# A change to a kernel

A Trainium2 kernel in raw Bass. Each change is traced through the code before it is run; then its result is given, and at the end why.

## The inputs

From the reference program:

~~~python
D_MODEL = 1024
BATCH = 1
SEQ = 256
DEPTH = 2
HEAD_DIM = 64
ATT_HEADS = D_MODEL // HEAD_DIM
ATT_WIDTH = ATT_HEADS * HEAD_DIM
ROT_DIM = HEAD_DIM // 4
ROPE_THETA = 500000.0
DILATED_PATTERNS = ((128, 1), (512, 4), (2048, 16))
MAX_REACH = 2048
Q_BLOCK = 128
SSM_WIDTH = D_MODEL // 2
SSM_GROUP = 16
SSM_GROUPS = SSM_WIDTH // SSM_GROUP
SSM_STATE = 64
POOL_WIDTH = 2 * D_MODEL
POOL_WINDOWS = (2, 4, 8, 16)
POOL_GROUP = POOL_WIDTH // len(POOL_WINDOWS)
EVEN_IN = 4 * ATT_WIDTH + 2 * SSM_WIDTH
EVEN_OUT = ATT_WIDTH + SSM_WIDTH
ODD_IN = 2 * POOL_WIDTH
N_EVEN = (DEPTH + 1) // 2
N_ODD = DEPTH // 2
RMS_EPS = 1e-6
RET_HEAD_DIM = 128
RET_WIDTH = D_MODEL // 2
RET_HEADS = RET_WIDTH // RET_HEAD_DIM
HGRN_HEAD_DIM = 128
HGRN_WIDTH = D_MODEL - RET_WIDTH
HGRN_HEADS = HGRN_WIDTH // HGRN_HEAD_DIM
MIX_WIDTH = RET_WIDTH + HGRN_WIDTH
IN_WIDTHS = [RET_WIDTH] * 4 + [HGRN_WIDTH] * 5
IN_COLS = sum(IN_WIDTHS)
RET_CHUNK = 128
HGRN_CHUNK = 64
ROPE_BASE = 10000.0
def setup_inputs(seed=0):
    out = dict(first_inputs(seed))
    for name, value in second_inputs(seed + 1).items():
        if name != "x":
            out[name + "_2"] = value
    return out
def setup_inputs(seed=0):
    import zlib
    import numpy as np
    out = dict(_drawn_inputs(seed))
    spreads = {}
    factors = {'ssm_a_re': 8.0,
     'ssm_glu_b': 5.917,
     'norm1_g_2': 2.822,
     'ret_norm_g_2': 6.363,
     'hgrn_norm_g_2': 6.573,
     'lower_bounds_2': 8.0,
     'norm2_g_2': 4.292,
     'final_norm_g_2': 2.832}
    for name, (base, spread) in spreads.items():
        noise = np.random.default_rng([zlib.crc32(name.encode()), seed]).standard_normal(out[name].shape)
        drawn = base * np.exp(spread * noise) if base else spread * noise
        out[name] = __import__('jax').numpy.asarray(drawn.astype(out[name].dtype))
    for name, factor in factors.items():
        out[name] = (out[name] * factor).astype(out[name].dtype)
    return out
~~~

## The kernel

This version passes the check below. Parts that the changes do not touch are left out, as marked.

~~~python
from contextlib import ExitStack
import math
import numpy as np
import concourse.bass as bass
from concourse import mybir
F32 = mybir.dt.float32
F32R = mybir.dt.float32r
U8 = mybir.dt.uint8
ALU = mybir.AluOpType
ACT = mybir.ActivationFunctionType
X = mybir.AxisListType.X
P = 128
S = 256
D = 1024
NT = S // P
DC = D // P
HEADS, HD = 16, 64
# ... lines 18 to 21 left out
SB = S // SL
WINDOWS = (2, 4, 8, 16)
POOL_W = 2048
RH, RD = 4, 128
LEVELS = 8
NE, CAP, FF = 16, 32, 1024
# ... lines 28 to 47 left out
for _name, _n in [("ident", P), ("attmask", 3 * P), ("rope_c", NT * 8), ("rope_s", NT * 8), ("block_start", SB), ("not_first", SB), ("none", 3 * 32),
                  ("rot_c", NT * 64), ("rot_s", NT * 64), ("slots", CAP), ("quarter", 1), ("round", 1), ("unround", 1)]:
# ... lines 50 to 52 left out
def constants():
    con = np.zeros((P, NCON), np.float32)
    put = lambda name, a: con.__setitem__((slice(None), slice(*CON[name])), np.asarray(a, np.float32).reshape(P, -1))
    put("ident", np.eye(P))
# ... lines 57 to 76 left out
    put("slots", np.broadcast_to(np.arange(1, CAP + 1), (P, CAP)))
# ... lines 78 to 93 left out
SSM_STEPS = {1: "U", 2: "G0 G1 G2 G3", 3: "G4 G5 G6 G7", 4: "V0 V1", 5: "T0 T1", 6: "T2 T3", 9: "Y0 V2", 10: "V3", 11: "Y1",
             13: "Y2", 14: "Y3", 16: "R"}
HEAD_STEPS = {8: (0, 1, 2, 2, 3), 9: (3, 4, 5, 7, 8), 10: (8, 9, 10, 12, 13), 11: (13, 14, 15, 17, 18)}
# ... lines 97 to 107 left out
def build(nc, a, out):
    with ExitStack() as ctx:
        def sb(name, shape, dt=F32):
            return ctx.enter_context(nc.sbuf_tensor(name, shape, dt))
        def sem(name):
            return ctx.enter_context(nc.semaphore(name))
        WORK = 17920
        shared = [("ring", [P, RING, SLOT]), ("xs", [P, NT, D]), ("xT", [P, DC, S]), ("work", [P, WORK])]
        with ExitStack() as names:
            ring, xs, xT, work = [names.enter_context(nc.sbuf_tensor(n, shape, F32)) for n, shape in shared]
        ring_r, xs_r, xT_r, work_r = [sb(n + "_parts", shape, F32R) for n, shape in shared]
# ... lines 119 to 125 left out
        DP = [ctx.enter_context(nc.psum_tensor(f"dense{i}", [P, 2, 512], F32)) for i in range(2)]
        WB = [ctx.enter_context(nc.psum_tensor(f"bank{i}", [P, 512], F32)) for i in range(4)]
# ... lines 128 to 133 left out
        ident = cn("ident")
        def area(at, pattern, **sizes):
# ... lines 136 to 138 left out
            assert at + n <= WORK, (at, n)
            return work[:, at:at + n].rearrange(pattern, **sizes)
# ... lines 141 to 149 left out
        B_AT, C_AT = 10240, 2048
# ... lines 151 to 176 left out
        nmax = area(15872, "p (h i) -> p h i", h=HEADS, i=NT)
        esum = area(15904, "p (h i) -> p h i", h=HEADS, i=NT)
        erec = area(15936, "p (h i) -> p h i", h=HEADS, i=NT)
        att = xs
        x0_lo = work_r[:, 0:2048].rearrange("p (c i s) -> p c i s", c=DC, i=NT)
        x0_hi = work_r[:, 2048:4096].rearrange("p (c s) -> p c s", c=DC)
        m0_lo = work_r[:, 0:2048].rearrange("p (c s) -> p c s", c=DC)
        m0_hi = x0_hi
# ... lines 185 to 189 left out
        part = lambda at: work_r[:, at:at + 4096].rearrange("p (c s) -> p c s", c=16)
        mix_hi, mix_lo = part(8192), part(13824)
        g_hi, g_lo = part(0), part(4096)
        x_lo = xs_r[:].rearrange("p i (c s) -> p c i s", c=DC)
# ... lines 194 to 241 left out
        units = []
        def by_columns(w, rows, lo, n):
            return w[0:rows, lo:lo + n].rearrange("(k p) n -> p k n", p=P), rows // P, n
        def by_rows(w, k0, nk):
            return w[k0 * P:(k0 + nk) * P, :].rearrange("(k p) n -> p k n", p=P), nk, w.shape[1]
        wi = a["even_w_in"][0]
        for lo in (4096, 0, 512, 1024, 1536, 2048, 2560, 4608, None, 3072, 3584):
            units.append(by_columns(a["ssm_glu_w"][0], SSM_W, 0, 512) if lo is None else by_columns(wi, D, lo, 512))
        for k0 in (8, 0, 4):
            units.append(by_rows(a["even_w_out"][0], k0, 4))
        for n in range(8):
            units.append(by_columns(a["odd_w_in"][0], D, 512 * n, 512))
        for g in range(4):
            units.append(by_columns(a["pool_w"][0][g], 512, 0, 512))
        for k in range(4):
            units.append(by_rows(a["odd_w_out"][0], 4 * k, 4))
        FIRST2, OUT2, MOE = [], [], []
        for l in range(2):
            FIRST2.append(len(units))
            for lo in (3584, 2048, 2560, 3072, 0, 512, 1024, 4096, 1536):
                units.append(by_columns(a["w_in_2"][l], D, lo, 512))
            OUT2.append(len(units))
            for k in (1, 0):
                units.append(by_rows(a["w_out_2"][l], 4 * k, 4))
            MOE.append(len(units))
            units += [None] * (6 * NE)
        landed = [sem(f"landed{i}") for i in range(RING + EXTRA)]
        unit_done = sem("unit_done")
        WHOLE = (FIRST2[1],)
        SPLIT = [u for u in range(9, len(units)) if units[u] and u not in WHOLE]
        user, place, high_place, slot_no, count_in, loads = [], [], [], [], [], [0] * (RING + EXTRA)
        for u in range(len(units)):
            extra = [(u - m) % WHEEL - 2 for m in MOE if 0 <= u - m < 6 * NE and 2 <= (u - m) % WHEEL < 2 + EXTRA]
            two = u in SPLIT and 2 * units[u][1] * units[u][2] > SLOT
# ... lines 276 to 288 left out
        def slot_of(u, parts=None):
            _, k, n = units[u]
            of = lambda mem, t, at=0: mem[:, t % RING, at:at + k * n].rearrange("p (k n) -> p k n", k=k)
            if not parts:
                return of(ring, place[u])
            return of(ring_r, high_place[u], SLOT // 2 if high_place[u] == place[u] else 0), of(ring_r, place[u])
# ... lines 295 to 297 left out
        lo_done = sem("lo_done")
# ... lines 299 to 304 left out
        g_lo_done = sem("g_lo_done")
# ... lines 306 to 314 left out
        tile0_ps = sem("tile0_ps")
# ... lines 316 to 318 left out
        dense_out = sem("dense_out")
        eps_set = sem("eps_set")
        gated = sem("gated")
# ... lines 322 to 350 left out
        sc_max = sem("sc_max")
        sc_exp = sem("sc_exp")
        et_ps = sem("et_ps")
        et_sb = sem("et_sb")
        o_sb = sem("o_sb")
        at_ps = sem("at_ps")
        at_sb = sem("at_sb")
# ... lines 358 to 408 left out
        def _(sp):
# ... lines 410 to 413 left out
            def load(u):
                src, k, n = units[u]
                if place[u] >= RING:
                    sp.wait_ge(unit_done, free_at(place[u]))
                sp.dma_start(slot_of(u), src).then_inc(landed[place[u] % RING], 16)
            for u in range(FIRST2[0]):
                load(u)
            for l in range(2):
# ... lines 422 to 425 left out
                def load_moe(e, j, turn=None):
                    u = MOE[l] + j
                    s = slot_no[u]
                    if turn is not None:
                        sp.wait_ge(unit_done, turn * (6 * TURN_E) + (u - WHEEL + 1))
                    elif j >= WHEEL:
                        sp.wait_ge(unit_done, u - WHEEL + 1)
                    elif s >= RING:
                        sp.wait_ge(gm_sb, 4 * (l + 1))
                    else:
                        sp.wait_ge(unit_done, free_at(place[u]))
# ... lines 437 to 456 left out
        def _(gp):
# ... lines 458 to 479 left out
            for w, t in enumerate((q_tok, k_tok)):
                gp.wait_ge(dense_out, 3 + 2 * w)
                hv = t.rearrange("p i (h c) -> p i h c", c=HD)
                for i in range(NT):
                    x1, x2 = hv[:, i, :, 0:8], hv[:, i, :, 8:16]
                    cc = cn("rope_c").rearrange("p (i c) -> p i c", i=NT)[:, i:i + 1, :].to_broadcast([P, HEADS, 8])
                    ss = cn("rope_s").rearrange("p (i c) -> p i c", i=NT)[:, i:i + 1, :].to_broadcast([P, HEADS, 8])
# ... lines 487 to 494 left out
            def high_part(u):
                gp.wait_ge(landed[slot_no[u]], 16 * count_in[u])
                gp.wait_ge(unit_done, free_at(high_place[u]))
                g.tensor_copy(slot_of(u, True)[0], slot_of(u)).then_inc(pool_hi_done, 1)
# ... lines 499 to 507 left out
            gp.wait_ge(pv_done, HEADS)
# ... lines 509 to 513 left out
            for l in range(2):
                for w, t in enumerate((rq_tok, rk_tok)):
                    gp.wait_ge(dense_out, 26 + 11 * l + 7 + w)
# ... lines 517 to 541 left out
        def _(act):
# ... lines 543 to 553 left out
            def norm_between(last, k):
                load_sqrt()
                for i in range(NT):
                    if i == 0:
                        act.wait_ge(tile0_ps, k)
                    else:
                        act.wait_ge(unit_done, last + 1)
                    rms(i, DP[i][:].rearrange("p a b -> p (a b)"))
                    act.wait_ge(x_ready, 2 * (k - 1) + i + 1)
                    rms(i, x[:, i, :])
            def tok_out(u, dst, lo, scale=1.0, d=None):
                act.wait_ge(unit_done, u + 1)
                s.activation(dst[:, :, lo:lo + 512], DP[u % 2 if d is None else d][:], ACT.Copy, scale=scale).then_inc(dense_out, 1)
            def t_out(u, dst, c0, func=ACT.Copy, d=None):
                act.wait_ge(unit_done, u + 1)
                s.activation(dst[:, c0:c0 + 4, :], DP[u % 2 if d is None else d][:].rearrange("p b (c s) -> p (b c) s", c=2),
                             func).then_inc(dense_out, 1)
# ... lines 571 to 596 left out
            def bpow_transposed(k):
                act.wait_ge(bt_ps, k + 1)
                both = bass.AP(tensor=cs.tensor, offset=B_AT + 2 * k * P, ap=[[WORK, P], [2048, 2], [P, 2], [1, P]])
                s.activation(both, WB[2 + k % 2][:].rearrange("p (f t n) -> p f t n", f=2, t=2), ACT.Copy).then_inc(bt_sb, 1)
# ... lines 601 to 608 left out
            def exps(h):
                act.wait_ge(sc_max, 2 * h + 2)
# ... lines 611 to 614 left out
            def high_part(u):
                act.wait_ge(landed[place[u] % RING], 16 * count_in[u])
                if high_place[u] > place[u]:
                    act.wait_ge(unit_done, free_at(high_place[u]))
                s.activation(slot_of(u, True)[0], slot_of(u), ACT.Copy).then_inc(hi_done, 1)
            act.wait_ge(unit_done, 1)
            s.activation(u_steps, DP[0][:].rearrange("p z (c b i) -> p (z c) i b", c=2, i=SL), ACT.Copy).then_inc(dense_out, 1)
# ... lines 622 to 646 left out
            for h in range(HEAD_STEPS[8][-1] - 1):
                exps(h)
            act.wait_ge(unit_done, 9)
            for c in range(4):
                s.activation(sg[:, c, :], DP[0][:, c // 2, (c % 2) * S:(c % 2 + 1) * S], ACT.Sigmoid,
                             bias=vc("glu_b", c)).then_inc(dense_out, 1)
            for n in (9, 10):
                for h in range(HEAD_STEPS[n - 1][-1] - 1, min(HEAD_STEPS[n][-1] - 1, HEADS)):
                    exps(h)
                t_out(n, gaT, 4 * (n - 9), ACT.Silu)
            for h in range(HEAD_STEPS[10][-1] - 1, HEADS):
# ... lines 658 to 672 left out
            for g, more in enumerate(((24, 25), (26,), (27,), ())):
                for u in more:
                    high_part(u)
                act.wait_ge(gated, 4 * (g + 1))
                s.activation(g_hi[:, 4 * g:4 * g + 4, :], gT[:, 4 * g:4 * g + 4, :], ACT.Copy).then_inc(g_hi_done, 1)
# ... lines 678 to 684 left out
            for l in range(2):
# ... lines 686 to 691 left out
                for d in range(2):
                    high_part(u + 4 + d)
                    act.wait_ge(unit_done, u + d + 3)
                    z = DP[d][:].rearrange("p b (c s) -> p (b c) s", c=2)
                    s.activation(decays[:, 1 - d], z, ACT.Sigmoid).then_inc(dense_out, 1)
                    s.activation(k2[:, d], z, ACT.Sigmoid, scale=-1.0).then_inc(dense_out, 1)
# ... lines 698 to 749 left out
                with act.Fori(0, NE) as e:
                    act.wait_ge(unit_done, e * 6 + (MOE[l] + 4))
# ... lines 752 to 761 left out
        def _(dve):
# ... lines 763 to 774 left out
            def gain_out(i, name, low=None):
                for half in range(2):
# ... lines 777 to 779 left out
                    if low is not None:
                        c = slice(4 * half, 4 * half + 4)
                        full = xs[:].rearrange("p i (c s) -> p c i s", c=DC)[:, c, i, :]
                        hi = xT_r[:, c, i * P:(i + 1) * P]
# ... lines 784 to 789 left out
            def norm_between(k, name):
                dve.wait_ge(row_in, 16 * k)
                for i in range(NT):
                    inverse(i)
                    stt(xs[:, i, :], DP[i][:].rearrange("p b n -> p (b n)"), rstd[:, i:i + 1], row[:], ALU.mult,
                        ALU.mult).then_inc(dense_out, 1)
                    dve.wait_ge(dense_out, {1: 14, 2: 24}[k] + i + 1)
# ... lines 797 to 799 left out
                    gain_out(i, name, x_lo if k == 1 else x_lo2)
# ... lines 801 to 836 left out
            pair = lambda at: bass.AP(tensor=cs.tensor, offset=at, ap=[[WORK, P], [2048, 2], [P, SSM_TILES], [1, 32]])
# ... lines 838 to 876 left out
            for t in range(SSM_TILES):
                dve.wait_ge(within_ps, t // 4 + 1)
                stt(within[t], ident, skip[:, 4 * (t % 4) + t // 4:4 * (t % 4) + t // 4 + 1], WB[2 + t // 4 % 2][:, P * (t % 4):P * (t % 4) + P], ALU.mult,
# ... lines 880 to 906 left out
            def spread_heads(hb):
                dve.wait_ge(pv_done, 4 * hb + 4)
                own.link(v.reciprocal(erec[:, 4 * hb:4 * hb + 4, :], esum[:, 4 * hb:4 * hb + 4, :]))
                for i in range(NT):
                    src = WB[3][:].rearrange("p (h i n) -> p i h n", h=4, i=NT)[:, i]
                    rec = erec[:, 4 * hb:4 * hb + 4, i:i + 1].to_broadcast([P, 4, HD])
                    tt(att[:, i, 256 * hb:256 * hb + 256].rearrange("p (h n) -> p h n", h=4), src, rec,
                       ALU.mult).then_inc(o_sb, 1)
            def low_part(u, quarter=None):
# ... lines 916 to 919 left out
                hi, lo = slot_of(u, True)
                if quarter is None:
                    tt(lo, slot_of(u), hi.bitcast(F32), ALU.subtract).then_inc(lo_done, 1)
                    return
                k = slice(units[u][1] * quarter // 4, units[u][1] * (quarter + 1) // 4)
                tt(lo[:, k], slot_of(u)[:, k], hi[:, k].bitcast(F32), ALU.subtract).then_inc(lo_done, 1)
# ... lines 926 to 928 left out
            for h in range(HEADS + 1):
                if h < HEADS:
# ... lines 931 to 933 left out
                    v.tensor_tensor_reduce(esc[h % 2][:, 0, :], WB[h % 2][:, 0:P], am[:, 0:P], -1.0, -MASKED,
                                           ALU.add, ALU.min, nmax[:, h, 0:1]).then_inc(sc_max, 1)
                    v.tensor_tensor_reduce(esc[h % 2][:, 1:3, :].rearrange("p k n -> p (k n)"), WB[h % 2][:, P:3 * P],
                                           am[:, P:3 * P], -1.0, -MASKED, ALU.add, ALU.min,
                                           nmax[:, h, 1:2]).then_inc(sc_max, 1)
                if h >= 1:
# ... lines 940 to 942 left out
                    v.tensor_copy(escT[(h - 1) % 2].rearrange("p k n -> p (k n)"),
                                  WB[2][:, 0:3 * P]).then_inc(et_sb, 1)
                if h >= 5 and (h - 5) % 4 == 0:
                    spread_heads((h - 5) // 4)
                if h == 5:
                    dve.wait_ge(dense_out, 12)
# ... lines 949 to 953 left out
            for b in range(4):
                dve.wait_ge(at_ps, b + 1)
                both = slice(2 * b, 2 * b + 2)
                own.link(tt(mT0[:, both, :], WB[b][:].rearrange("p (c s) -> p c s", c=2), gaT[:, both, :], ALU.mult))
                own.link(v.tensor_copy(m0_hi[:, both, :], mT0[:, both, :]))
                tt(m0_lo[:, both, :], mT0[:, both, :], m0_hi[:, both, :].bitcast(F32), ALU.subtract).then_inc(at_sb, 1)
# ... lines 960 to 973 left out
            for g, more in enumerate(((24, 25), (), (26,), ())):
                for u in more:
                    low_part(u)
                dve.wait_ge(unit_done, 23 + g)
                d = DP[g % 2]
                for c in range(4):
                    ins = stt(gT[:, 4 * g + c, :], d[:, c // 2, (c % 2) * S:(c % 2 + 1) * S], vc("pscale", 4 * g + c),
                              gT[:, 4 * g + c, :], ALU.mult, ALU.mult).then_inc(gated, 1)
                dve.wait_ge(g_hi_done, g + 1)
                c = slice(4 * g, 4 * g + 4)
                tt(g_lo[:, c, :], gT[:, c, :], g_hi[:, c, :].bitcast(F32), ALU.subtract).then_inc(g_lo_done, 1)
# ... lines 985 to 989 left out
            for l in range(2):
# ... lines 991 to 994 left out
                for d in range(2):
                    dve.wait_ge(dense_out, DO + 4 + 2 * d)
# ... lines 997 to 1020 left out
                view = lambda at, dims: bass.AP(tensor=q2.tensor, offset=at, ap=[[WORK, P]] + dims)
                def operands(n):
# ... lines 1023 to 1025 left out
                    both = [[RH * S + half, 2], [2 * half, nb], [1, half]]
                    return (view(Q2_AT, both), view(D0 + 1, [[M - 1, 2], [2, nb], [0, half]]),
                            view(K2_AT, both), view(D0 + M + 1, [[-(M + 1), 2], [2, nb], [0, half]]))
# ... lines 1029 to 1068 left out
                def merge(k):
                    gain, gate = ((f"ret_{l}", rgT), (f"hgrn_{l}", hgT))[k]
                    for b in range(2):
                        dve.wait_ge(gm_ps, 4 * l + 2 * (1 - k) + b + 1)
                        both = slice(4 * k + 2 * b, 4 * k + 2 * b + 2)
# ... lines 1074 to 1077 left out
                        own.link(v.tensor_copy(m_hi[:, both, :], mT[:, both, :]))
                        tt(m_lo[:, both, :], mT[:, both, :], m_hi[:, both, :].bitcast(F32), ALU.subtract).then_inc(gm_sb, 1)
                dve.wait_ge(dense_out, DO + 10)
# ... lines 1081 to 1087 left out
                dve.wait_ge(dense_out, DO + 11)
                merge(0)
                for i in range(NT):
                    if i == 0:
                        dve.wait_ge(tile0_ps, 3 + l)
                    else:
                        dve.wait_ge(unit_done, MOE[l])
                    tt(x[:, i, :], x[:, i, :], DP[i][:].rearrange("p b n -> p (b n)"), ALU.add).then_inc(x_ready, 1)
# ... lines 1096 to 1127 left out
                def expert_out(e):
                    dve.wait_ge(unit_done, e * 6 + (MOE[l] + 6))
                    v.tensor_copy(ye, WB[3][:, 0:256]).then_inc(ye_sb, 1)
                def choose(e, first=False):
                    if not first:
                        dve.wait_ge(wsel_sb, e * 2 + 2 * NE * l)
                    tt(csel, slot[:, :, bass.ds(e, 1)].to_broadcast([P, NT, CAP]),
                       cn("slots").unsqueeze(1).to_broadcast([P, NT, CAP]), ALU.is_equal).then_inc(csel_sb, 1)
# ... lines 1136 to 1153 left out
                for i in range(NT):
                    for b in range(2):
                        tt(x[:, i, 512 * b:512 * b + 512].rearrange("p (r n) -> p r n", r=2),
                           x[:, i, 512 * b:512 * b + 512].rearrange("p (r n) -> p r n", r=2),
                           DP[b][:, :, 256 * i:256 * i + 256], ALU.add).then_inc(x_ready, 1)
# ... lines 1159 to 1169 left out
        def _(pe):
            mm, tr = nc.tensor.matmul, nc.tensor.transpose
            def arrived(u):
                if u in SPLIT:
                    pe.wait_ge(lo_done, vector_lows(u))
                else:
                    pe.wait_ge(landed[place[u] % RING], 16 * count_in[u])
            def ahead(slots, n):
                if n < len(slots):
                    for step in slots[n]:
                        step()
            def products(o, x_parts, y_parts, start, stop):
                mm(o, x_parts[0], y_parts[0], start=start, stop=False)
                mm(o, x_parts[0], y_parts[1], start=False, stop=False)
                return mm(o, x_parts[1], y_parts[0], start=False, stop=stop)
            def token_unit(u, act_T, d, slots=()):
                w = slot_of(u, u in SPLIT)
                nk = units[u][1]
                arrived(u)
                for i in range(NT):
                    for k in range(nk):
                        if k % (nk // 2) == 0:
                            ahead(slots, 2 * i + k // (nk // 2))
                        if u in SPLIT:
                            last = products(d[:, i, :], [t[:, k, i * P:(i + 1) * P] for t in act_T[:1]] +
                                            [act_T[1][:, k, i, :]], [t[:, k, :] for t in w], k == 0, k == nk - 1)
                        else:
                            last = mm(d[:, i, :], act_T[:, k, i, :], w[:, k, :], start=k == 0, stop=k == nk - 1)
                last.then_inc(unit_done, 1)
            def t_unit(u, act_T, d, slots=()):
                w = slot_of(u, u in SPLIT)
                nk = units[u][1]
                arrived(u)
                for c in range(4):
                    ahead(slots, c)
                    for k in range(nk):
                        if u in SPLIT:
                            last = products(d[:, c // 2, (c % 2) * S:(c % 2 + 1) * S].rearrange("p (i s) -> p i s", i=NT),
                                            [t[:, k, c * P:(c + 1) * P] for t in w],
                                            [act_T[0][:, k, :].rearrange("p (i s) -> p i s", i=NT), act_T[1][:, k]],
                                            k == 0, k == nk - 1)
                            continue
                        last = mm(d[:, c // 2, (c % 2) * S:(c % 2 + 1) * S], w[:, k, c * P:(c + 1) * P],
                                  act_T[:, k, :], start=k == 0, stop=k == nk - 1)
                last.then_inc(unit_done, 1)
            def rows_unit(u, act_T, first, last_unit, slots=()):
                w = slot_of(u, u in SPLIT)
                arrived(u)
                for i in range(NT):
                    for n in range(2):
                        ahead(slots, 2 * i + n)
                        for k in range(4):
                            if u in SPLIT:
                                last = products(DP[i][:, n, :], [t[k][:, i * P:(i + 1) * P] for t in act_T],
                                                [t[:, k, 512 * n:512 * n + 512] for t in w], first and k == 0,
                                                last_unit and k == 3)
                                continue
                            last = mm(DP[i][:, n, :], act_T[k][:, i * P:(i + 1) * P], w[:, k, 512 * n:512 * n + 512],
                                      start=first and k == 0, stop=last_unit and k == 3)
# ... lines 1229 to 1234 stand in the diff
                pe.wait_ge(xs_ready, count["xs"])
                transpose_rows(xs, i)
            def transpose_rows(rows, i):
                for half in range(2):
                    for c in range(4):
                        last = tr(WB[2 * i + half][:, c * P:(c + 1) * P],
                                  rows[:, i, (4 * half + c) * P:(4 * half + c + 1) * P], ident)
                    last.then_inc(xt_ps, 1)
# ... lines 1243 to 1251 stand in the diff
            tile_in_xT()
            tile_in_xT()
            tiles_of = lambda c: range(4 * c, 4 * c + 4)
            def b_transposes(_):
                pe.wait_ge(bmat_in, 16)
                for c in range(4):
                    for f in range(2):
                        last = tr(WB[c // 2][:].rearrange("p (c j f m) -> p c f j m", c=2, j=4, f=2)[:, c % 2, f], b_rows[:, c, f, :],
                                  ident)
                last.then_inc(bmat_ps, 1)
            def blocks(_):
                pe.wait_ge(dense_out, 1)
                pe.wait_ge(bmat_sb, 2)
                for c in range(4):
                    for i in range(SL):
                        for j in range(4):
                            r = slice(32 * j, 32 * j + 32)
                            last = mm(WB[j][32 * i:32 * i + 32, SB * c:SB * c + SB], ident[r, r],
                                      u_steps[r, c, i, :], start=True, stop=True)
                last.then_inc(u_ps, 1)
            def bpow_transposes(k):
                if k == 0:
                    pe.wait_ge(bpow_ready, 1)
                    pe.wait_ge(u_sb, 4)
                if k >= 2:
                    pe.wait_ge(bt_sb, k - 1)
                for f in range(2):
                    for t in range(2):
                        last = tr(WB[2 + k % 2][:, (2 * f + t) * P:(2 * f + t + 1) * P], bpow[f][:, 2 * k + t, :], ident)
                last.then_inc(bt_ps, 1)
            def within_blocks(c):
                if c == 0:
# ... lines 1284 to 1307 left out
            def outputs(c):
# ... lines 1309 to 1314 left out
                for t in tiles_of(c):
                    o, at = WB[2 + c % 2][:, SB * (t % 4):SB * (t % 4) + SB], SB * (t % 4)
                    mm(o, within[t], u_blocks[:, t, :], start=True, stop=False, skip_group_check=True)
                    for f in range(2):
                        last = mm(o[:, 1:SB], cpow[f][:, t, :], state[c % 2][:, f, at:at + SB - 1], start=False, stop=f == 1,
                                  skip_group_check=True)
                last.then_inc(y_ps, 1)
            def by_token(_):
                pe.wait_ge(yb_sb, 4)
                pe.wait_ge(drive_used, 4)
                for c in range(4):
                    for j in range(4):
                        for i in range(SL):
                            t, r = 4 * c + j, slice(32 * i, 32 * i + 32)
                            last = mm(WB[i][32 * j:32 * j + 32, SB * c:SB * c + SB], ident[r, r], y_blocks[r, t, :],
                                      start=True, stop=True)
                last.then_inc(yt_ps, 1)
            SSM_STEP = {"U": blocks, "G": bpow_transposes, "T": within_blocks, "V": drives, "Y": outputs, "R": by_token}
            def qk_transposes(b):
# ... lines 1334 to 1337 left out
                if b >= 4:
                    pe.wait_ge(qk_sb, b - 3)
                for c in range(2):
                    for i in range(NT):
                        ch = 2 * (b % 4) + c
                        last = tr(WB[b % 4][:, (2 * c + i) * P:(2 * c + i + 1) * P], src[:, i, ch * P:(ch + 1) * P], ident)
                last.then_inc(qk_ps, 1)
            def head_step(h):
                if h == 0:
                    pe.wait_ge(qk_sb, 8)
                if h < HEADS:
                    if h >= 2:
                        pe.wait_ge(sc_max, 2 * h - 2)
                    r, c = slice(64 * (h % 2), 64 * (h % 2) + 64), h // 2
                    mm(WB[h % 2][:, 0:P], qT[r, c, 0:P], kT[r, c, 0:P], start=True, stop=True)
                    mm(WB[h % 2][:, P:3 * P], qT[r, c, P:S], kT[r, c, :], start=True, stop=True).then_inc(sc_ps, 1)
                if 1 <= h <= HEADS:
                    g = h - 1
                    pe.wait_ge(sc_exp, 2 * g + 2)
                    if g >= 1:
                        pe.wait_ge(et_sb, g)
                    for k in range(3):
                        last = tr(WB[2][:, k * P:(k + 1) * P], esc[g % 2][:, k, :], ident)
                    last.then_inc(et_ps, 1)
                if h >= 2:
                    g = h - 2
                    pe.wait_ge(et_sb, g + 1)
                    if g % 4 == 0 and g >= 4:
                        pe.wait_ge(o_sb, 2 * (g // 4))
                    o = WB[3][:].rearrange("p (h i n) -> p h i n", h=4, i=NT)[:, g % 4]
                    e = escT[g % 2]
                    vh = v_tok[:, :, g * HD:(g + 1) * HD]
# ... lines 1370 to 1375 stand in the diff
            t_unit(0, xT, DP[0], [[], [at(b_transposes, 0)], [], []])
            for m in range(1, 11):
                if m > 1:
                    pe.wait_ge(dense_out, read_out[m - 2])
                if m < 7:
                    slots = [[at(SSM_STEP[w[0]], int(w[1:] or 0)) for w in SSM_STEPS.get(4 * (m - 1) + c, "").split()]
                             for c in range(4)]
                    token_unit(m, xT[:].rearrange("p k (i s) -> p k i s", i=NT), DP[m % 2], slots)
                elif m == 7:
                    t_unit(m, xT, DP[m % 2], [[at(qk_transposes, 2 * c), at(qk_transposes, 2 * c + 1)] for c in range(4)])
                else:
                    if m == 8:
                        pe.wait_ge(yg_ready, 4)
                    b = HEAD_STEPS[m]
                    if m == 9:
                        pe.wait_ge(x_lo_done, 1)
                    t_unit(m, yg if m == 8 else (x0_hi, x0_lo), DP[m % 2], [[at(head_step, h) for h in range(b[c], b[c + 1])] for c in range(4)])
# ... lines 1393 to 1418 stand in the diff
                    if n >= 4:
                        pe.wait_ge(mix_lo_done, n - 3)
                    for c in range(2):
                        ch = 4 * g + 2 * b + c
                        o = WB[n % 4][:, c * S:(c + 1) * S]
                        mm(o, u_tok[:, 0, ch * P:(ch + 1) * P], poolm[:, g, 0:S], start=True, stop=False)
# ... lines 1425 to 1433 stand in the diff
                else:
                    pe.wait_ge(gated, 4 * (g - 1))
# ... lines 1436 to 1445 stand in the diff
                if l == 1:
                    transpose_x(1)
                tile_in_xT()
                def level(n):
                    pe.wait_ge(lv_ready, LV * l + (2 * n + 1 if n >= 2 else 3))
                    if 1 <= n < LEVELS:
                        pe.wait_ge(km_ready, (LEVELS - 1) * l + n)
                    if n >= 2:
                        pe.wait_ge(lv_sb, 18 * l + 2 * (n - 1))
                    for tl in range(NT):
                        for h in range(RH):
                            o = WB[2 * (n % 2) + tl][:, h * P:(h + 1) * P]
                            here = h * S + tl * P
                            if n == 0:
                                x_, y_ = kdiag[:, h, tl * P:(tl + 1) * P], qs[:, h, tl * P:(tl + 1) * P]
                            elif n == LEVELS:
                                t = 1 - tl
                                x_, y_ = k2[:, tl, h, tl * P:(tl + 1) * P], q2[:, t, h * S + t * P:h * S + (t + 1) * P]
                            else:
                                half = 1 << (n - 1)
                                x_ = kmix[n % 2][:, here:here + P]
                                y_ = bass.AP(tensor=q2.tensor, offset=Q2_AT + here, ap=[
                                    [WORK, P], [2 * half, P // (2 * half)], [RH * S + half, 2], [1, half]])
                                o = o.rearrange("p (m r n) -> p m r n", r=2, n=half)
                            last = mm(o, x_, y_, start=True, stop=True)
                    last.then_inc(lv_ps, 1)
                def hgrn_out():
                    pe.wait_ge(lv_sb, 18 * (l + 1))
                    for j in range(NT):
                        for h in range(RH):
                            o, c = WB[2 + j][:, h * P:(h + 1) * P], slice(h * P, (h + 1) * P)
                            mm(o, pairs[:, j, h, :], v2_tok[:, j, c], start=True, stop=False)
                            last = mm(o, cross[:, 1 - j, h, :], v2_tok[:, 1 - j, c], start=False, stop=True)
                    last.then_inc(ho_ps, 1)
                def ret_transposes(w):
# ... lines 1481 to 1483 left out
                    for h in range(RH):
                        for i in range(NT):
                            c = (h % 2) * S + i * P
                            last = tr(WB[h // 2][:, c:c + P], (rq_tok, rk_tok)[w][:, i, h * P:(h + 1) * P], ident)
# ... lines 1488 to 1490 left out
                        pe.wait_ge(rt_sb, 4 * (l + 1))
                    if h >= 2:
                        pe.wait_ge(rs_sb, RH * l + h - 1)
                    for i in range(NT):
                        last = mm(WB[h % 2][:, i * S:(i + 1) * S], rkT[:, h, i * P:(i + 1) * P], rqT[:, h, :],
                                  start=True, stop=True)
                    last.then_inc(rs_ps, 1)
                def ret_out(h):
                    if h == 0:
                        pe.wait_ge(mix_tok, 4 * l + 2)
                        pe.wait_ge(dense_out, DO + 9)
                    pe.wait_ge(rs_sb, RH * l + h + 1)
                    for j in range(NT):
                        for i in range(NT):
                            last = mm(WB[2 + j][:, h * P:(h + 1) * P], rsc[h % 2][:, i, j * P:(j + 1) * P],
                                      rv_tok[:, i, h * P:(h + 1) * P], start=i == 0, stop=i == 1)
                    last.then_inc(rp_ps, 1)
                def mix_transposes(k):
                    if k == 0:
                        pe.wait_ge(mix_tok, 4 * (l + 1))
                    for b in range(2):
                        for c in range(2):
                            for i in range(NT):
                                ch = 4 * k + 2 * b + c
                                last = tr(WB[2 * (1 - k) + b][:, (2 * c + i) * P:(2 * c + i + 1) * P],
                                          mix[:, i, ch * P:(ch + 1) * P], ident)
                        last.then_inc(gm_ps, 1)
                read_out = (1, 2, 4, 6, 7, 8, 9, 10, 11)
                ahead_of = {4: [[], [], [at(level, 0)], [at(level, 1)]],
                            5: [[at(level, 2)], [at(level, 3)], [at(level, 4)], [at(level, 5)]],
                            6: [[at(level, 6)], [at(level, 7)], [at(level, 8)], [hgrn_out]],
# ... lines 1522 to 1528 stand in the diff
                    if n >= 2:
                        pe.wait_ge(dense_out, DO + read_out[n - 2])
                    if u + n in WHOLE:
                        token_unit(u + n, xs[:].rearrange("p i (c s) -> p c i s", c=DC), DP[n % 2], ahead_of.get(n, ()))
                        continue
                    (token_unit if n in (0, 4, 5, 6) else t_unit)(u + n, (xT_r, x_lo2), DP[n % 2], ahead_of.get(n, ()))
                pe.wait_ge(dense_out, DO + 11)
                for n in range(2):
                    pe.wait_ge(gm_sb, 4 * l + 2 * (n + 1))
                    chunks = range(4 - 4 * n, 8 - 4 * n)
                    rows_unit(OUT2[l] + n, [[t[:, c, :] for c in chunks] for t in (m_hi, m_lo)], n == 0, n == 1,
                              [[], [], [at(mix_transposes, 0)], []] if n == 0 else ())
                pe.wait_ge(router_in, 32)
                for i in range(NT):
                    pe.wait_ge(x_ready, 5 + 6 * l + i)
                    transpose_rows(x, i)
                    tile_in_xT()
                    for k in range(DC):
                        last = mm(WB[0][:, NE * i:NE * i + NE], xT[:, k, i * P:(i + 1) * P], wr[:, l, k, :], start=k == 0,
                                  stop=k == DC - 1)
                last.then_inc(lg_ps, 1)
                pe.wait_ge(aff_sb, l + 1)
                for i in range(NT):
                    last = tr(WB[1][0:NE, i * P:(i + 1) * P], aff[:, i, :], ident)
                last.then_inc(aff_ps, 1)
                pe.wait_ge(zero_set, l + 2)
                yb = [DP[r // 2][:, r % 2, :] for r in range(4)]
                for r in range(4):
                    last = mm(yb[r], zeros, xT[:, 0:2, :].rearrange("p c s -> p (c s)"), start=True, stop=True)
                    if r >= 2:
                        last.then_inc((ge_ps, gt_ps)[r - 2], 1)
                pe.wait_ge(slot_sb, l + 1)
                for i in range(NT):
                    last = tr(WB[2][:, NE * i:NE * i + NE], rankT[:, i * P:(i + 1) * P], ident[0:NE, 0:NE])
# ... lines 1563 to 1574 left out
                def gathered(e):
                    pe.wait_ge(ge_sb, e + (NE * l + 1))
                    for b in range(2):
                        last = tr(WB[1][:, b * P:(b + 1) * P], xe[:, b, :], ident)
                    last.then_inc(xe_ps, 1)
                def expert(e, j0, turn=None, more=True):
# ... lines 1581 to 1587 left out
                    for j in range(4):
# ... lines 1589 to 1594 left out
                        last.then_inc(unit_done, 1)
# ... lines 1596 to 1598 left out
                    for i in range(NT):
                        last = tr(WB[1][:, 256 + i * P:256 + (i + 1) * P], wsel[:, i].rearrange("p q c -> p (q c)"), ident)
                    last.then_inc(gt_ps, 1)
                    pe.wait_ge(hid_sb, one)
                    for b in range(2):
                        last = tr(WB[2][:, b * P:(b + 1) * P], hid[:, :, b], ident)
# ... lines 1605 to 1608 left out
                    for j in range(2):
                        w = in_place(4 + j)
                        for qq in range(2):
                            for b in range(2):
                                q = 2 * j + qq
                                for r in range(4):
                                    at = qq * 2 * FF + b * FF + 256 * r
                                    last = mm(WB[3][32 * r:32 * r + 32, 0:256], hidT[:, b, 32 * q:32 * q + 32],
                                              w[:, at:at + 256], start=q == 0 and b == 0, stop=q == 3 and b == 1,
                                              skip_group_check=True)
                        last.then_inc(unit_done, 1)
# ... lines 1620 to 1680 left out
~~~

## The check

Each version is built for the chip and then run in the instruction-level simulator with its race detector on. The run must end, and the outputs must be finite and agree with the reference within bounds. A version can fail by a data race, a semaphore race, a deadlock, NaN or inf, wrong values, a read of memory that it has not written, or a refusal by the build. The simulator fills memory that was never written with NaN and refuses most reads of bytes that still belong to an earlier tile. The race detector takes semaphore waits and drains, with what follows from them, as order. Queue order serves between TensorE's matmuls and transposes, except in the row-tile case below; on another engine it does not order a compute instruction's write after an earlier compute instruction's read, whatever the distance. It also counts as data races, when nothing orders them, two engines on one PSUM bank and 32-partition quadrant, reads included; two matmuls from different row tiles of one tiling mode into one bank and quadrant; and two Pool instructions in which different Q7 cores both read or both write the same 16 partitions, the cores being counted from each operand's start partition. A wait on an engine's compute instruction covers its earlier compute instructions. Most reads of SBUF or PSUM bytes last written under another tensor's name are refused, padding included.

## Change 1, to the kernel above

~~~diff
--- before.py
+++ after.py
@@ -1229,6 +1229,30 @@
                     if i == 0 and last_unit:
                         last.then_inc(tile0_ps, 1)
                 last.then_inc(unit_done, 1)
+            def rows_pair(u, act_T, slots=()):
+                for i in range(NT):
+                    for v in range(2):
+                        w = slot_of(u + v, True)
+                        ahead(slots, 2 * i + v)
+                        if i == 0:
+                            arrived(u + v)
+                        for n in range(2):
+                            for k in range(4):
+                                last = products(DP[i][:, n, :], [t[k][:, i * P:(i + 1) * P] for t in act_T[v]],
+                                                [t[:, k, 512 * n:512 * n + 512] for t in w], False, v == 1 and k == 3)
+                        if i == 0 and v == 1:
+                            last.then_inc(tile0_ps, 1)
+                        if i == 1:
+                            last.then_inc(unit_done, 1)
+            def token_half(u, act_T, d, i, slots=()):
+                w = slot_of(u, True)
+                nk = units[u][1]
+                for k in range(nk):
+                    if k % (nk // 2) == 0:
+                        ahead(slots, k // (nk // 2))
+                    last = products(d[:, i, :], [act_T[0][:, k, i * P:(i + 1) * P], act_T[1][:, k, i, :]],
+                                    [t[:, k, :] for t in w], k == 0, k == nk - 1)
+                return last
             count = {"xs": 0, "xT": 0}
             def transpose_x(i):
                 count["xs"] += 1
@@ -1243,9 +1267,6 @@
             def tile_in_xT():
                 count["xT"] += 2
                 pe.wait_ge(xT_ready, count["xT"])
-            def second_tile():
-                transpose_x(1)
-                tile_in_xT()
             pe.wait_ge(small_in, 32)
             for i in range(NT):
                 transpose_x(i)
@@ -1370,6 +1391,15 @@
                     mm(o[:, 0, :], e[:, 0, :], vh[:, 0, :], start=True, stop=True)
                     mm(o[:, 1, :], e[:, 1, :], vh[:, 0, :], start=True, stop=False)
                     mm(o[:, 1, :], e[:, 2, :], vh[:, 1, :], start=False, stop=True).then_inc(pv_done, 1)
+            def att_transposes(b):
+                pe.wait_ge(sc_max, 2 * HEADS)
+                pe.wait_ge(et_sb, HEADS)
+                pe.wait_ge(o_sb, 4 if b < 2 else 8)
+                for c in range(2):
+                    for i in range(NT):
+                        ch = 2 * b + c
+                        last = tr(WB[b][:, (2 * c + i) * P:(2 * c + i + 1) * P], att[:, i, ch * P:(ch + 1) * P], ident)
+                last.then_inc(at_ps, 1)
             def at(step, n):
                 return lambda: step(n)
             read_out = (1, 2, 3, 4, 5, 6, 7, 8, 12, 13, 14)
@@ -1393,26 +1423,17 @@
             pe.wait_ge(gs_lo_done, 1)
             pe.wait_ge(dense_out, 14)
             rows_unit(11, [[t[:, c, :] for c in range(4)] for t in (gs_hi, gs_lo)], True, False,
-                      [[at(head_step, h) for h in range(HEAD_STEPS[11][c], HEAD_STEPS[11][c + 1])] for c in range(4)])
-            pe.wait_ge(o_sb, 8)
-            for b in range(4):
-                for c in range(2):
-                    for i in range(NT):
-                        ch = 2 * b + c
-                        last = tr(WB[b][:, (2 * c + i) * P:(2 * c + i + 1) * P], att[:, i, ch * P:(ch + 1) * P], ident)
-                last.then_inc(at_ps, 1)
-            for n in range(2):
-                pe.wait_ge(at_sb, 2 * n + 2)
-                rows_unit(12 + n, [[t[:, 4 * n + c, :] for c in range(4)] for t in (m0_hi, m0_lo)], False, n == 1)
+                      [[at(head_step, h) for h in range(HEAD_STEPS[11][c], HEAD_STEPS[11][c + 1])] +
+                       ([at(att_transposes, 0), at(att_transposes, 1)] if c == 3 else []) for c in range(4)])
+            for b in (2, 3):
+                att_transposes(b)
+            pe.wait_ge(at_sb, 2)
+            rows_pair(12, [[[t[:, 4 * n + c, :] for c in range(4)] for t in (m0_hi, m0_lo)] for n in range(2)],
+                      [[], [lambda: pe.wait_ge(at_sb, 4)], [], []])
             transpose_x(0)
             tile_in_xT()
             pe.wait_ge(pool_in, 16)
-            for g in range(4):
-                if g >= 2:
-                    pe.wait_ge(dense_out, 16 + g - 1)
-                if g == 1:
-                    pe.wait_ge(dense_out, 16)
-                token_unit(14 + g, (xT_r, x_lo), DP[g % 2], [[], [], [second_tile], []] if g == 0 else ())
+            def pooled(g):
                 pe.wait_ge(dense_out, 16 + g + 1)
                 for b in range(2):
                     n = 2 * g + b
@@ -1425,9 +1446,22 @@
                         last = mm(o[:, P:S], u_tok[:, 1, ch * P:(ch + 1) * P], poolm[:, g, S:3 * P], start=False,
                                   stop=True)
                     last.then_inc(mix_ps, 1)
+            both = (xT_r, x_lo)
+            arrived(14)
+            token_half(14, both, DP[0], 0, [[], [at(transpose_x, 1)]])
+            arrived(15)
+            pe.wait_ge(dense_out, 16)
+            token_half(15, both, DP[1], 0)
+            tile_in_xT()
+            for u in (14, 15):
+                token_half(u, both, DP[u % 2], 1).then_inc(unit_done, 1)
+            for g in (2, 3):
+                pe.wait_ge(dense_out, 16 + g - 1)
+                token_unit(14 + g, both, DP[g % 2], [[], [at(pooled, 0)], [], [at(pooled, 1)]] if g == 2 else
+                           [[], [], [at(pooled, 2)], []])
             for g in range(4):
-                pe.wait_ge(dense_out, 16 + 4 + g - 1)
-                t_unit(18 + g, (xT_r, x_lo), DP[g % 2])
+                pe.wait_ge(dense_out, 16 + 4 + g - 2)
+                t_unit(18 + g, (xT_r, x_lo), DP[g % 2], [[], [at(pooled, 3)], [], []] if g == 0 else ())
             for g in range(4):
                 if g < 2:
                     pe.wait_ge(dense_out, 16 + 8 - 1 + g)
@@ -1436,10 +1470,13 @@
                 pe.wait_ge(mix_lo_done, 2 * g + 2)
                 c = slice(4 * g, 4 * g + 4)
                 t_unit(22 + g, (mix_hi[:, c, :], mix_lo[:, c, :].rearrange("p c (i s) -> p c i s", i=NT)), DP[g % 2])
-            pe.wait_ge(gated, 16)
-            for n in range(4):
+            g_rows = lambda n: [[t[:, 4 * n + c, :] for c in range(4)] for t in (g_hi, g_lo)]
+            pe.wait_ge(gated, 12)
+            for n in range(2):
                 pe.wait_ge(g_lo_done, n + 1)
-                rows_unit(26 + n, [[t[:, 4 * n + c, :] for c in range(4)] for t in (g_hi, g_lo)], n == 0, n == 3)
+                rows_unit(26 + n, g_rows(n), n == 0, False, [[], [], [lambda: pe.wait_ge(gated, 16)], []] if n == 0 else ())
+            pe.wait_ge(g_lo_done, 3)
+            rows_pair(28, [g_rows(2), g_rows(3)], [[], [lambda: pe.wait_ge(g_lo_done, 4)], [], []])
             for l in range(2):
                 u, DO = FIRST2[l], 26 + 11 * l
                 transpose_x(0)
@@ -1522,7 +1559,7 @@
                             7: [[at(ret_transposes, 0)], [at(ret_transposes, 1)], [at(ret_scores, 0)], [at(ret_scores, 1)]],
                             8: [[at(ret_out, 0), at(ret_scores, 2)], [at(ret_out, 1), at(ret_scores, 3)],
                                 [at(ret_out, 2)], [at(ret_out, 3), at(mix_transposes, 1)]]}
-                ahead_of[0] = [[], [], [tile_in_xT if l else second_tile], []]
+                ahead_of[0] = [[], [] if l else [at(transpose_x, 1)], [tile_in_xT], []]
                 for n in range(9):
                     if n == 1 and l == 0:
                         pe.wait_ge(dense_out, DO)
~~~

### Trace

1. Hunks in order.
- New helpers `rows_pair` (two row units, tile 0 of both, then tile 1) and `token_half` (one 128-token half). They touch DP, `lo_done`, `tile0_ps`, `unit_done`.
- `second_tile` removed.
- New `att_transposes(b)`: WB[b], waits on `sc_max`, `et_sb`, `o_sb`, increments `at_ps`.
- Unit 11: transposes 0 and 1 join its last slot. Units 12 and 13 become a pair.
- Units 14 and 15 run as interleaved halves. The pooling products become `pooled(g)`, placed in slots of units 16, 17 and 18.
- Units 18..21: the `dense_out` wait goes from `16 + 4 + g - 1` to `16 + 4 + g - 2`.
- Units 26..29: `gated` wait split, 28 and 29 paired.
- `ahead_of[0]`: transpose in slot 1, arrival wait in slot 2.

2. `att_transposes`. WB[0] and WB[1] were last read by the score reductions, and `sc_max` 32 covers 16 heads with two increments each. WB[2] was last read by the 16 copies behind `et_sb` 16. WB[3] was last read by `spread_heads(3)`, covered by `o_sb` 8. For b < 2 the chunks are 0..3, att columns 0:512, written by `spread_heads` 0 and 1, giving `o_sb` 4. Do the slot waits block on work still to be issued? Head step 17 is in the same slot, ahead of the transposes, and all steps before it are issued, so no cycle appears.

3. Can the Vector merges now overwrite something unit 11 still reads? They write `mT0`, `m0_hi` and `m0_lo` while the last quarter of unit 11 reads `gs_hi` and `gs_lo`. `m0_lo` and `m0_hi` are work 0:4096, where `x0` lived, whose readers are issued before unit 11. The placement of `gs_*` and `mT0` is left out, so this stays undecided.

4. `rows_pair(12)`. Unit 11 opened all four DP banks with start, so `False` accumulates. Stop falls at v=1, k=3. v=0 uses chunks 0..3 after `at_sb` 2; v=1 has `at_sb` 4 in slot 1, before its products. `unit_done` 13 and 14 arise in tile 1, after each weight's last read. `tile0_ps` comes at i=0, v=1, once per pair. TensorE matmuls complete in program order, so both signals are sound.

5. Does `arrived(13)` before `unit_done` 13 close a cycle? That depends on `free_at` and the ring placement, which are left out; nothing printed shows a cycle.

6. Units 14 and 15. `token_half` has nk=8, so slot 1 fires at k=4 and `transpose_x(1)` is issued before `arrived(15)`. Unit 15 writes DP[1] after `dense_out` 16, the second norm output. Tile 1 operands are read after the second `tile_in_xT`. Each half fills its own bank with its own start. These close.

7. Pooling. `pooled(g)` waits `dense_out` 17+g. Its banks: pooled(0) WB[0],[1]; pooled(1) WB[2],[3], both after the two arrivals in xT; pooled(2) and (3) wait `mix_lo_done` for n-3. Unit 16 now needs its low part before `pooled(0)` is issued. The Vector order there is in omitted lines, so a cycle cannot be shown or excluded.

8. Count `dense_out`. `read_out` ends at 14 for unit 10. The norm adds 15 and 16 (`{1: 14, 2: 24}[k] + i + 1`). Units 14..17 then give 17, 18, 19, 20, and units 18..21 give 21, 22, 23, 24, which agrees with the norm base 24 and DO = 26. The kept wait before unit 22, `16 + 8 - 1 + g` = 23, is exactly unit 20's output, the previous use of DP[0].

9. Units 18..21 with the new constant.
- g=0: unit 18 writes DP[0], last read by the output of unit 16 (19). The wait says 18, but `pooled(2)` inside unit 17 already waited for 19. Covered.
- g=1: unit 19 writes DP[1], read by unit 17's output (20). The wait says 19, but `pooled(3)` in slot 1 of unit 18 waited for 20. Covered.
- g=2: unit 20 writes DP[0], read by unit 18's output (21). The wait says 20. The last `pooled` wait was also 20. Not covered.
- g=3: unit 21 writes DP[1], read by unit 19's output (22). The wait says 21. Not covered.

10. Does another wait in unit 20 order it after that ACT read? Its remaining wait is `arrived(20)`, on `lo_done`, fed by the high part of unit 20. The ACT line placing that high part is left out. The printed neighbours run it two units ahead and before the output: `high_part(u + 4 + d)` precedes `act.wait_ge(unit_done, u + d + 3)`, and high parts 24 and 25 precede the first `gated` wait. With that pattern, `lo_done` for unit 20 does not follow the ACT read of unit 18. Ring reuse follows `unit_done`, a PE signal, and says nothing about ACT reading DP[0].

11. Consequence: unit 18's last matmul releases the ACT read of both banks of DP[0]. PE runs unit 19, then writes DP[0] for unit 20 with no wait on that read. Unit 19 usually takes longer than the read, but elapsed time is not order for the detector. The Trainium skill's PSUM page makes an engine pair on one bank and quadrant a collision and asks for a semaphore guard by bank.

12. Units 26..29. Unit 26 tile 0 writes DP[0], last read at g=2, covered by `gated` 12. Tile 1 writes DP[1], last read at g=3, and `gated` 16 stands in slot 2, ahead of it. `g_lo_done` 1, 2, 3, 4 each precede the rows used. `rows_pair(28)` continues the accumulation without start.

13. `ahead_of[0]`: for l=0, transpose in slot 1 and arrival in slot 2, just before i=1. For l=1 the transpose was issued earlier. Both close.

14. Weighing: the hidden ring and Vector order leave some chance of a deadlock, and a hidden ACT order could cover step 9. The printed counts show DP reuse one increment short for units 20 and 21. A data race on DP[0] between TensorE and ScalarE is the likeliest first failure.

Verdict before the run: it fails with a data race (chance of passing: 22 in 100).

### Result

The version failed with a data race.

~~~text
PsumBankConflict: PSUM bank conflict (core 0): PE WRITE(dense0) and the earlier Activation READ(dense0) both use PSUM bank 0, partitions 0-31, and nothing orders them: the earlier instruction is Activation instruction #126 and engine PE is only synchronized with Activation instructions through #125.
Prior Instruction I-975 : ACT Activation wait:S[unit_done]>=19 out=[dt.float32@work_set+4096:[[17920, 128], [1, 1024]]] in=[dt.float32@dense0_set:[[1024, 128], [1, 1024]], 0, 1, 0] func=ActivationFunctionType.Silu  update:S[dense_out]++1
Current Instruction I-4287 :  PE Matmult wait:S[lo_done]>=12 out=[dt.float32@dense0_set:[[1024, 128], [1, 256]]] in=[dt.float32r@xT_parts_set:[[2048, 128], [1, 256]], dt.float32r@ring_parts_set+8192:[[24576, 128], [1, 128]]] start_tensor_calc=True stop_tensor_calc=False tile_size=(128, 128) tile_position=(0, 0) 
~~~

## Trying a fix

Step 9, case g=2, found it. `unit_done` 19 marks unit 18's output, which raises `dense_out` to 21; the PE matmul behind `lo_done` 12 is unit 20 and waited only for 20, hence #126 is not covered. Unit 21 has the same slip, so `- 1` must return.

~~~diff
--- before.py
+++ after.py
@@ -1461,5 +1461,5 @@
                            [[], [], [at(pooled, 2)], []])
             for g in range(4):
-                pe.wait_ge(dense_out, 16 + 4 + g - 2)
+                pe.wait_ge(dense_out, 16 + 4 + g - 1)
                 t_unit(18 + g, (xT_r, x_lo), DP[g % 2], [[], [at(pooled, 3)], [], []] if g == 0 else ())
             for g in range(4):
~~~

Units 18 to 21 now wait for 19, 20, 21 and 22, each the last output read from their DP buffer. For g=0 and g=1 `pooled(2)` and `pooled(3)` wait for the same counts, and for g=2 and g=3 the outputs need only finished units, so no new cycle appears. The moved pooling slots stay. The risk is a fault hidden further on, in the pair 28 and 29 or in `ahead_of[0]`, whose printed counts close. Chance of passing: 86 in 100.

The patched version passed the check.

The pass confirms that the wait before units 20 and 21 was short and that no second fault showed in the simulator; the patched version was not run on a chip. The patch cures the fault. For units 18 and 19 it adds no order, since `pooled(2)` and `pooled(3)` already waited for 19 and 20. It gives up only the lowered constant, which for units 20 and 21 had left out the order on the last reader. Unit 21's slip was not tested alone, and no further place shows it.

## Why change 1 failed

The deciding rule is in the check and in the Trainium skill's PSUM page: two engines on one bank and quadrant need an order between them. Before the change, `16 + 4 + g - 1` asked on each trip for the previous reader of the buffer.

On a chip nothing holds PE back if ScalarE falls behind in the read of unit 18's output: unit 18's result could be overwritten or the bank could collide. Unit 19 lies between, so an actual overlap was not shown.

The trace in hindsight. Step 9 decided it, with step 8's count. The reported pair is the one it named first.

Step 10 inferred ScalarE's order for unit 20's high part from neighbouring code, because the placing line is left out; the message confirms that the wait on `lo_done` does not cover the read.

Steps 3, 5 and 7 stayed open on left-out lines: the `gs_*` placement, ring reuse, and the Vector order around `pooled(0)`. The patched version keeps those parts and passes, so the simulator finds no race or deadlock there; that settles nothing for a chip.

To carry over. When a wait that guards the reuse of a buffer is lowered or moved, recount for every trip which increment stands for the last reader of that buffer, and look for another wait that already covers it; such waits may cover only the first trips.
